# A change to a kernel

A Trainium2 kernel in Tile. Each change is traced through the code before it is run; then its result is given, and at the end why.

## The inputs

From the reference program:

~~~python
D_MODEL = 2048
BATCH = 1
SEQ = 256
DEPTH = 1
ATTN_WIDTH = D_MODEL // 2
HEAD_DIM = 64
N_DIFF_HEADS = ATTN_WIDTH // (2 * HEAD_DIM)
SSM_WIDTH = D_MODEL // 2
SSM_GROUP = 16
N_SSM_GROUPS = SSM_WIDTH // SSM_GROUP
SSM_STATE = 64
D_FF = -(-8 * D_MODEL // (3 * 256)) * 256
IN_COLS = 3 * ATTN_WIDTH + SSM_WIDTH + 2 * D_MODEL
Q_BLOCK = 128
EPS = 1e-6
DT_MIN = 1e-3
DT_MAX = 1e-1
NEG_INF = -1e30
kernel_name = "hybrid_diffattn_s5_gated_block"
_first_inputs = setup_inputs
_narrow_inputs = setup_inputs
~~~

The reference program's inputs, by name, type and shape:

~~~text
x: float32 [1, 256, 2048]
w_in: float32 [1, 2048, 8192]
lambda_q1: float32 [1, 64]
lambda_k1: float32 [1, 64]
lambda_q2: float32 [1, 64]
lambda_k2: float32 [1, 64]
subln_w: float32 [1, 128]
ssm_a_re: float32 [1, 64, 64]
ssm_a_im: float32 [1, 64, 64]
ssm_log_dt: float32 [1, 64]
ssm_b_re: float32 [1, 64, 64, 16]
ssm_b_im: float32 [1, 64, 64, 16]
ssm_c_re: float32 [1, 64, 16, 64]
ssm_c_im: float32 [1, 64, 16, 64]
ssm_d: float32 [1, 64, 16]
w_glu: float32 [1, 1024, 1024]
b_glu: float32 [1, 1024]
w_attn_branch: float32 [1, 1024, 2048]
w_ssm_branch: float32 [1, 1024, 2048]
w_out: float32 [1, 2048, 2048]
norm_mix_pre: float32 [1, 2048]
norm_mix_post: float32 [1, 2048]
w_ffn_gate: float32 [1, 2048, 5632]
w_ffn_up: float32 [1, 2048, 5632]
w_ffn_down: float32 [1, 5632, 2048]
norm_ffn_pre: float32 [1, 2048]
norm_ffn_post: float32 [1, 2048]
~~~

## The kernel

This version passes the check below. Parts that the changes do not touch are left out, as marked.

~~~python
import math
from contextlib import ExitStack
import concourse.bass as bass
import concourse.tile as tile
from concourse import mybir
from concourse.masks import make_identity
from concourse._compat import with_exitstack
F32 = mybir.dt.float32
F32R = mybir.dt.float32r
BF16 = mybir.dt.bfloat16
I32 = mybir.dt.int32
AF = mybir.ActivationFunctionType
ALU = mybir.AluOpType
AX = mybir.AxisListType
PSUM = bass.MemoryType.PSUM
P = 128
S = 256
DM = 2048
DFF = 5632
NH = 8
NG = 8
EPS = 1e-6
LAM_INIT = 0.8 - 0.6 * math.exp(0.0)
SIDE = 1.4
class InOrder:
    def __init__(self, tc, engine, pin):
        self.tc, self.engine, self.pin = tc, engine, pin
    def __getattr__(self, name):
        f = getattr(self.engine, name)
        def call(*a, **kw):
            ins = f(*a, **kw)
            return self.tc.keep_in_program_order(ins) if self.pin[0] else ins
        return call
class Block:
    def __init__(self, name, nk, load, lhs, evac, order=None, pre=None, post=None,
                 budget=0.0, alloc=None, mm=None, ensure=None, before=None):
        self.name, self.nk, self.load, self.lhs, self.evac = name, nk, load, lhs, evac
        self.order, self.pre, self.post, self.budget = order, pre, post, budget
        self.alloc, self.mm, self.ensure = alloc, mm, ensure
        self.before = before or {}
        self.sets, self.pairs = None, {}
def bank_order(nk, head=1, tail=2):
    steps = []
    banks = [(t, c) for t in range(2) for c in range(2)]
    if head:
        steps.append([(k, t, c) for t, c in banks for k in range(head)])
    for k in range(head, nk - tail):
        steps.append([(k, t, c) for t, c in banks])
    if tail:
        steps.append([(k, t, c) for t, c in banks for k in range(nk - tail, nk)])
    return steps
# ... lines 52 to 63 left out
        if tail:
            for c in range(2):
                steps.append([(k, t, c) for k in range(nk - tail, nk)])
    return steps
@with_exitstack
def hybrid_block_kernel(
    ctx: ExitStack,
    tc: tile.TileContext,
    x, w_in, lambda_q1, lambda_k1, lambda_q2, lambda_k2, subln_w,
    ssm_a_re, ssm_a_im, ssm_log_dt, ssm_b_re, ssm_b_im, ssm_c_re, ssm_c_im, ssm_d,
    w_glu, b_glu, w_attn_branch, w_ssm_branch, w_out, norm_mix_pre, norm_mix_post,
    w_ffn_gate, w_ffn_up, w_ffn_down, norm_ffn_pre, norm_ffn_post, out,
):
    nc = tc.nc
    pin = [True]
    V, A, T = (InOrder(tc, e, pin) for e in (nc.vector, nc.scalar, nc.tensor))
    G = nc.gpsimd
    dram = ctx.enter_context(tc.tile_pool(name="dram", bufs=1, space=bass.MemoryType.DRAM))
    stack_u = dram.tile([NG, 2, 3, 32, 2, S], F32, name="stack_u")
    stack_b = dram.tile([NG, 2, 3, 32, 2, 2, P], F32, name="stack_b")
    x, out = x[0], out[0]
    w_in, w_glu, w_wa, w_ws, w_out = w_in[0], w_glu[0], w_attn_branch[0], w_ssm_branch[0], w_out[0]
    w_g, w_u, w_d = w_ffn_gate[0], w_ffn_up[0], w_ffn_down[0]
    const = ctx.enter_context(tc.tile_pool(name="const", bufs=1))
    tpool = ctx.enter_context(tc.tile_pool(name="tpool", bufs=2))
    b8 = ctx.enter_context(tc.tile_pool(name="b8", bufs=6))
    acc_pool = ctx.enter_context(tc.tile_pool(name="acc", bufs=4, space=PSUM))
    side_pool = ctx.enter_context(tc.tile_pool(name="side", bufs=2, space=PSUM))
    ring = ctx.enter_context(tc.tile_pool(name="ring", bufs=1))
    gap = ctx.enter_context(tc.tile_pool(name="gap", bufs=1))
    phase = ctx.enter_context(ExitStack())
    mixp = phase.enter_context(tc.tile_pool(name="mixp", bufs=1))
    late = {}
    uid = [0]
    def nm(s):
        uid[0] += 1
        return f"{s}_{uid[0]}"
    def side():
        return side_pool.tile([P, 512], F32, tag="side", name=nm("side"))
    def side2():
        return side_pool.tile([P, 2, 512], F32, tag="side2", name=nm("side2"), bufs=1)
    cyc = dict(n=0, t=None)
    def side4():
        cyc["n"] += 1
        if cyc["n"] % 4 == 3:
            cyc["t"] = side2()
        return side() if cyc["n"] % 4 in (1, 2) else cyc["t"][:, 1 if cyc["n"] % 4 == 0 else 0, :]
    def big8(dtype=F32, shape=(P, 2048)):
        return b8.tile(list(shape), dtype, tag="b8", name=nm("b8"))
    def small(shape, tag, dtype=F32, bufs=1, pool=None):
        return (pool or mixp).tile(list(shape), dtype, tag=tag, name=nm(tag), bufs=bufs)
    class Scratch:
        def __init__(self, pieces):
            self.t = pieces
            self.at = [0] * len(pieces)
            self.tags = {}
        def tile(self, shape, dtype=F32, tag=None, name=None, bufs=1):
            n = 1
            for d in shape[1:]:
                n *= d
            key = (tag, n)
            if tag is None or key not in self.tags:
                i = next(i for i, a in enumerate(self.at) if a + n <= self.t[i].shape[1])
                self.tags[key] = (i, self.at[i])
                self.at[i] += n
            i, a = self.tags[key]
            v = self.t[i][:shape[0], a:a + n]
            if len(shape) == 3:
                v = v.rearrange("p (a b) -> p a b", a=shape[1])
            return v
    ga = gap.tile([P, 2, 2, 1024], F32, name="ga")
    flat = []
    state = dict(loaded=0, split=0, cap=None, pair=False)
    sums = ga[:, 0].rearrange("p a b -> p (a b)")
    raws, his, los = {}, {}, {}
    def do_load(i):
        blk, k = flat[i]
        if blk.sets:
            kind, kk = blk.sets[k]
            if kind == "D":
                r = ring.tile([P, 1, 1024], F32, tag="raw", name=nm("raw"), bufs=4)
                blk.load(kk, r)
                raws[i] = r[:, 0, :]
            elif kk not in blk.pairs:
                pair = [ga[:, 1, a, :].unsqueeze(1) for a in range(2)]
                for a, r in enumerate(pair):
                    blk.load(kk + a, r)
                blk.pairs[kk] = [r[:, 0, :] for r in pair]
                state["pair"] = True
            return 1
        if late.get("ffn") and i % 8 in (4, 6) and (blk.name != "down" or k >= 8):
            r = big8(shape=(P, 2, 1024))
            blk.load(k, r)
            raws[i], raws[i + 1] = r[:, 0, :], r[:, 1, :]
            return 2
        r = ring.tile([P, 1, 1024], F32, tag="raw", name=nm("raw"), bufs=4)
        blk.load(k, r)
        raws[i] = r[:, 0, :]
        return 1
    def do_split(i):
        blk, k = flat[i]
        if late and i % 5 >= 3:
            h = late["pool"].tile([P, 1024], F32R, tag="hi", name=nm("hi"), bufs=2)
            l = late["pool"].tile([P, 1024], F32R, tag="lo", name=nm("lo"), bufs=2)
        else:
            h = ring.tile([P, 1024], F32R, tag="hi", name=nm("hi"), bufs=3)
            l = ring.tile([P, 1024], F32R, tag="lo", name=nm("lo"), bufs=3)
        if i == 0:
            first_split(h, l, raws.pop(0))
            his[i], los[i] = h, l
            return
        if blk.ensure:
            blk.ensure(k)
        if blk.sets and blk.sets[k][0] != "D":
            kind, kk = blk.sets[k]
            r1, r2 = blk.pairs[kk]
            raw = dict(R2=r2, B1=r1[:, 0:512], T13=sums[:, 0:1024], T24=sums[:, 1024:2048])[kind]
        else:
            raw = raws.pop(i)
        his[i], los[i] = h, l
        h, l = h[:, 0:raw.shape[1]], l[:, 0:raw.shape[1]]
        A.copy(h, raw)
        V.tensor_tensor(l, raw, h.bitcast(F32), op=ALU.subtract)
        if blk.sets and blk.sets[k][0] == "B1":
            do_sums()
            state["pair"] = False
    def do_sums():
        pair = ga[:, 1].rearrange("p a (c n) -> p a c n", c=2)
        b21, b22 = pair[:, 1, 0], pair[:, 1, 1]
        t1, t3, t2, t4 = (sums[:, 512 * n:512 * n + 512] for n in range(4))
        V.tensor_tensor(sums[:, 0:1024].rearrange("p (a n) -> p a n", a=2), pair[:, :, 1], pair[:, 0], op=ALU.subtract)
        V.tensor_tensor(t2, b22, t1, op=ALU.subtract)
        V.tensor_tensor(t4, b21, t2, op=ALU.subtract)
    def ensure(i):
        ahead = min(i + (4 if late else 2 if i else 1), len(flat) - 1)
        hi_i = ahead if state["cap"] is None else min(ahead, state["cap"])
        last = min(ahead + (8 if late.get("ffn") else 4), len(flat) - 1)
        def loads():
            while state["loaded"] <= last:
                blk, k = flat[state["loaded"]]
                if blk.sets and blk.sets[k][0] == "R2" and state["pair"]:
                    break
                state["loaded"] += do_load(state["loaded"])
        loads()
        while state["split"] <= hi_i:
            do_split(state["split"])
            state["split"] += 1
            loads()
    def cap(blk, n, start=False):
        state["cap"] = None if n is None else blk.base + n
        if start:
            pin[0] = True
    def unpin():
        pin[0] = False
    tasks = []
    def pump(budget):
        was, pin[0] = pin[0], False
        while budget > 0 and tasks:
            try:
                r = next(tasks[0][1])
                if r == "switch":
                    tasks.append(tasks.pop(0))
                else:
                    budget -= r
            except StopIteration:
                tasks.pop(0)
        pin[0] = was
        return budget
    carry = [0.0]
    def drain(name):
        while any(n == name for n, _ in tasks):
            try:
                if next(tasks[0][1]) == "switch":
                    tasks.append(tasks.pop(0))
            except StopIteration:
                tasks.pop(0)
    def run_block(blk, base):
        if blk.pre:
            blk.pre()
        accs = blk.alloc() if blk.alloc else {
            (t, c): acc_pool.tile([P, 512], F32, tag="acc", name=nm("acc"))
            for t in range(2) for c in range(2)}
        seen = {}
        total = {}
        for st in blk.order:
            for m in st:
                key = blk.akey(m) if hasattr(blk, "akey") else (m[1], m[2])
                total[key] = total.get(key, 0) + 1
        queued = []
        for n_st, st in enumerate(blk.order):
            if n_st in blk.before:
                blk.before[n_st]()
            ensure(base + max(m[0] for m in st))
            for m in st:
                k, t, c = m
                key = blk.akey(m) if hasattr(blk, "akey") else (t, c)
                n = seen.get(key, 0)
                seen[key] = n + 1
                first, last = n == 0, n + 1 == total[key]
                h, l = his[base + k], los[base + k]
                if base == 0 and k < 3:
                    queued.append((accs[key], blk.lhs(k, t), h, l, slice(c * 512, c * 512 + 512), first, k))
                elif blk.mm:
                    blk.mm(m, accs, h, l, first, last)
                else:
                    xh, xl = blk.lhs(k, t)
                    ps = accs[key]
                    cs = slice(c * 512, c * 512 + 512)
                    T.matmul(ps, xh, h[:, cs], start=first, stop=False)
                    T.matmul(ps, xh, l[:, cs], start=False, stop=False)
                    T.matmul(ps, xl, h[:, cs], start=False, stop=last)
                if last:
                    blk.evac(key, accs)
            queued.sort(key=lambda q: (q[6], q[4].start))
            for n in range(3):
                for ps, x2, h, l, cs, first, _ in queued:
                    T.matmul(ps, x2[n // 2], (l if n == 1 else h)[:, cs], start=first and n == 0, stop=False)
            if base == 0 and st[0][0] == 1:
                pin[0] = False
            queued.clear()
            carry[0] += blk.budget * len(st) / 4.0
# ... lines 285 to 290 left out
    def load_std(w, col):
        def f(k, r):
            nc.sync.dma_start(
                r, w[k * P:(k + r.shape[1]) * P, col:col + 1024].rearrange("(a p) c -> p a c", p=P))
        return f
    ident = const.tile([P, P], F32, name="ident")
    make_identity(nc, ident)
    identb = const.tile([P, P], BF16, name="identb")
    maskb = const.tile([P, P], BF16, name="maskb")
    half = const.tile([P, 4], F32, name="half")
    V.memset(half, -0.5)
    def transpose(dst, src, rows=P):
        T.transpose(dst, src, ident[:rows, :rows])
    xT_h = tpool.tile([P, 16, S], F32R, tag="T16", name="xT_h")
    xT_l = tpool.tile([P, 16, S], F32R, tag="T16", name="xT_l")
    xn = [big8(), big8()]
    wrow = const.tile([16, P], F32, name="wrow")
    A.dma_start(wrow, norm_mix_pre[0].rearrange("(a p) -> a p", p=P))
    prow = const.tile([96, P], F32, name="prow")
# ... lines 310 to 318 left out
    def load_x(cb):
        for t in range(2):
            nc.sync.dma_start(xn[t][:, cb * 512:cb * 512 + 512],
                              x[t * P:(t + 1) * P, cb * 512:cb * 512 + 512])
    def load_x0(cc):
        for t in range(2):
            nc.sync.dma_start(xn[t][:, cc:cc + 256], x[t * P:(t + 1) * P, cc:cc + 256])
    load_x0(0)
    A.activation(const.tile([P, 1], F32, name="pretab"), half[:, :1], AF.Identity)
    warm = big8(BF16, (P, P))
    V.memset(warm, 0.0)
    def warm_up(n):
        for _ in range(n):
            T.matmul(wps[:, :P], warm, warm, start=True, stop=True)
    wps = side()
    warm_up(20)
    wmix = const.tile([P, 16], F32, name="wmix")
# ... lines 336 to 338 left out
    par = const.tile([P, 96], F32, name="par")
    wffn, bglu, dT, are, aim = (par[:, a:b] for a, b in ((0, 16), (16, 24), (24, 32), (32, 64), (64, 96)))
    ssx = const.tile([P, 2, 4], F32, name="ssx")
    def x_transposes(kk):
        ps = side4()
        for j in range(2):
            for t in range(2):
                k = 2 * kk + j
                transpose(ps[:, j * S + t * P:j * S + t * P + P], xn[t][:, k * P:(k + 1) * P])
        return ps
    def x_hi(k, ps):
        c = k % 2 * S
        A.activation(xT_h[:, k, :], ps[:, c:c + S], AF.Identity, scale=wmix[:, k:k + 1])
    def x_lo(k, ps):
        c = k % 2 * S
        V.scalar_tensor_tensor(xT_l[:, k, :], ps[:, c:c + S], wmix[:, k:k + 1],
                               xT_h[:, k, :].bitcast(F32), op0=ALU.mult, op1=ALU.subtract)
    def x_piece(kk):
        ps = x_transposes(kk)
        for k in (2 * kk, 2 * kk + 1):
            x_hi(k, ps)
            x_lo(k, ps)
    def make_rstd(ss, n, tag, inv):
        ms = const.tile([P, n], F32, name=nm(tag + "m"))
        V.tensor_scalar(ms, ss, inv, EPS, op0=ALU.mult, op1=ALU.add)
        r = const.tile([P, n], F32, name=nm(tag))
        G.tensor_tensor(r, ms, half[:, :n], op=ALU.pow)
        return r
    hold = {}
    def x_norm(i):
        if 0 <= i < 8:
            t, cb = i % 2, i // 2
            tc.keep_in_program_order(A.activation(
                small([P, 512], "prob", bufs=2), xn[t][:, cb * 512:cb * 512 + 512], AF.Square,
                accum_out=ssx[:, t, cb:cb + 1]))
        if i == 7:
            tot = const.tile([P, 2], F32, name="ssxt")
            V.tensor_reduce(tot, ssx, axis=AX.X, op=ALU.add)
            hold["rstd"] = make_rstd(tot, 2, "rstdx", 1.0 / DM)
    def dve_exp(dst, src, n, pool):
        M = 12582912.0 + 127.0
        t = {k: pool.tile([P, n], F32, tag=f"ex{k}", name=nm("ex")) for k in "xkrp"}
# ... lines 381 to 390 left out
    def dve_sincos(s_out, c_out, th, n, pool):
        M = 12582912.0
        t = {k: pool.tile([P, n], F32, tag=f"sc{k}", name=nm("sc")) for k in "qnzsca"}
# ... lines 394 to 398 left out
        def trunc(v, bits):
            f = struct.unpack("<I", struct.pack("<f", v))[0]
            f &= ~((1 << (24 - bits)) - 1)
            return struct.unpack("<f", struct.pack("<I", f))[0]
# ... lines 403 to 435 left out
    def prep():
# ... lines 437 to 440 left out
        fl = lambda t_: t_.rearrange("p a b -> p (a b)")
        pp = Scratch([ga.rearrange("p a b c -> p (a b c)"), fl(small([P, 4, S], "sre")), fl(small([P, 4, S], "sim"))])
        braw = [big8(shape=(32, 2048)) for _ in range(2)]
        for ap, r, n in rows:
            G.dma_start(prow[r:r + n, :], ap)
        for t_, ap in zip(braw, (ssm_b_re, ssm_b_im)):
            G.dma_start(t_, ap[0].rearrange("(a g) p h -> a (g p h)", g=2))
        cn = [mixp.tile([P, NG, 64], F32, name=nm("cn")) for _ in range(2)]
        for t_, ap in zip(cn, (ssm_c_re, ssm_c_im)):
            G.dma_start(t_, ap[0].rearrange("(a g) h p -> (g h) a p", g=8))
        ldt = pp.tile([32, 2], F32, name="ldt")
        G.dma_start(ldt, ssm_log_dt[0].rearrange("(a g) -> a g", g=2))
        lamv = pp.tile([P, 4, 64], F32, name="lamv")
        for j, ap in enumerate((lambda_q1, lambda_k1, lambda_q2, lambda_k2)):
            G.dma_start(lamv[:, j, :], ap.broadcast_to([P, 64]))
        subw = const.tile([P, P], F32, name="subw")
# ... lines 457 to 461 left out
        ldx = pp.tile([32, 2, 64], F32, name="ldx")
        V.tensor_copy(ldx, ldt.unsqueeze(2).broadcast_to([32, 2, 64]))
        ps = side()
        transpose(ps[:, :32], ldx.rearrange("a g p -> a (g p)"), 32)
        e_in = pp.tile([P, 34], F32, name="e_in")
        V.tensor_copy(e_in[:, 0:32], ps[:, :32])
        lm = pp.tile([P, 2, 64], F32, name="lm")
        V.tensor_tensor(lm, lamv[:, 0:4:2, :], lamv[:, 1:4:2, :], op=ALU.mult)
        V.tensor_reduce(e_in[:, 32:34], lm, axis=AX.X, op=ALU.add)
        e1 = pp.tile([P, 34], F32, name="e1")
        dve_exp(e1, e_in, 34, pp)
        yield 2.0
        nlam = const.tile([P, 1], F32, name="nlam")
# ... lines 475 to 480 left out
        adt = pp.tile([P, 32], F32, name="adt")
        V.tensor_tensor(adt, are, dt, op=ALU.mult)
        rr = mixp.tile([P, 32], F32, name="rr")
# ... lines 484 to 486 left out
        th = pp.tile([P, 8, 32], F32, name="th")
# ... lines 488 to 491 left out
        sn = pp.tile([P, 8, 32], F32, name="sn")
        cs = pp.tile([P, 8, 32], F32, name="cs")
        fl = lambda t_: t_.rearrange("p a b -> p (a b)")
        yield from dve_sincos(fl(sn), fl(cs), fl(th), 256, pp)
        w = [pp.tile([P, 32], F32, name=nm("cw")) for _ in range(6)]
# ... lines 497 to 521 left out
        bb = [mixp.tile([P, 32, 16], F32, name=nm("bb")) for _ in range(2)]
        bc = lambda c_: c_.unsqueeze(1).broadcast_to([P, 16, 32])
        tmp = [pp.tile([P, 16, 32], F32, name=nm("bt")) for _ in range(2)]
        for o, (c0, c1, op) in enumerate(((cre, cim, ALU.subtract), (cim, cre, ALU.add))):
            V.tensor_tensor(tmp[0], bps[0], bc(c0), op=ALU.mult)
            V.tensor_tensor(tmp[1], bps[1], bc(c1), op=ALU.mult)
# ... lines 528 to 530 left out
        for base, levels in ((0, 4), (4, 3)):
            c_ = mixp.tile([P, 32, 1 << levels], F32, name=nm("tabc"))
            s_ = mixp.tile([P, 32, 1 << levels], F32, name=nm("tabs"))
# ... lines 534 to 539 left out
            t1 = pp.tile([P, 32, 8], F32, tag="tt1", name=nm("tt1"))
            t2 = pp.tile([P, 32, 8], F32, tag="tt2", name=nm("tt2"))
            for l in range(levels):
                n = 1 << l
                pc = cs[:, base + l, :].unsqueeze(2).broadcast_to([P, 32, n])
                ps_ = sn[:, base + l, :].unsqueeze(2).broadcast_to([P, 32, n])
                G.tensor_tensor(t1[:, :, :n], c_[:, :, :n], pc, op=ALU.mult)
                G.tensor_tensor(t2[:, :, :n], s_[:, :, :n], ps_, op=ALU.mult)
# ... lines 548 to 553 left out
        hold.update(bb=bb, tabs=tabs, cn=cn)
        blkB, blkC = [], []
        for i in range(2):
            blkB.append([mixp.tile([P, 4, 32], F32, name=nm("blkB")) for _ in range(2)])
            blkC.append([mixp.tile([P, 4, 32], F32, name=nm("blkC")) for _ in range(2)])
            for t_ in blkB[i] + blkC[i]:
                G.memset(t_, 0.0)
        hold.update(blkC=blkC)
        yield 0.1
        bh, bl = (ga[:, i, :, :].rearrange("p a (c o q) -> p (a c) o q", c=4, o=2) for i in range(2))
        for gg in range(NG // 2):
            ps = side()
# ... lines 566 to 576 left out
            yield 0.7
        for n, t_ in enumerate((bh, bh, bl)):
            for j in range(4):
                nc.sync.dma_start(stack_b[:, j // 2, n, :, j % 2].rearrange("g q o n -> q g o n"), t_[32 * j:32 * j + 32])
                yield 0.2
    def table(hh):
# ... lines 583 to 587 left out
        up = lambda t_: t_[:, :, P:S].rearrange("p j (a b) -> p j a b", b=16)
        lo = lambda t_: t_[:, sl, :].unsqueeze(2).broadcast_to([P, 2, 8, 16])
        hi = lambda t_: t_[:, sl, :].unsqueeze(3).broadcast_to([P, 2, 8, 16])
        G.tensor_tensor(up(tcs), hi(ca), lo(cb), op=ALU.mult)
        G.tensor_tensor(t2, hi(sa), lo(sb), op=ALU.mult)
# ... lines 593 to 597 left out
    def mirror(tcs, tss):
        A.copy(tcs[:, :, 0:P], tcs[:, :, S - 1:P - 1:-1])
        A.mul(tss[:, :, 0:P], tss[:, :, S - 1:P - 1:-1], -1.0)
    def u_parts():
        un = hold["u"]
        uT = big8(shape=(P, 8, S))
        hold["yT"] = uT
        uh, ul = big8(shape=(P, 8, S)), big8(shape=(P, 8, S))
        for kk in range(4):
            ps = side()
            for j in range(2):
                for t in range(2):
                    k = 2 * kk + j
                    transpose(ps[:, j * S + t * P:j * S + t * P + P],
                              un[:, t * 1024 + k * P:t * 1024 + (k + 1) * P])
            ks = slice(2 * kk, 2 * kk + 2)
            fl = lambda t_: t_[:, ks, :].rearrange("p a b -> p (a b)")
            A.copy(fl(uT), ps)
            A.copy(fl(uh).bitcast(F32R), ps)
            V.tensor_tensor(fl(ul), ps, fl(uh), op=ALU.subtract)
            yield 0.6
        for n, t_ in enumerate((uh, ul, uh)):
            for j in range(4):
                nc.sync.dma_start(stack_u[:, j // 2, n, :, j % 2].rearrange("g q n -> q g n"), t_[32 * j:32 * j + 32])
                yield 0.3
    def ssm():
# ... lines 624 to 626 left out
        def finish(g, bC, sre, sim):
            yp = side()
            for o, st in enumerate((sre, sim)):
                for j in range(4):
                    T.matmul(yp[32 * j:32 * j + 32, :S], bC[o][:, j, :], st[:, j, :],
                             start=(o == 0), stop=(o == 1), skip_group_check=True)
            V.scalar_tensor_tensor(uT[:, g, :], uT[:, g, :], dT[:, g:g + 1], yp[:, :S],
                                   op0=ALU.mult, op1=ALU.add)
        def group(g):
            cn, bC = hold["cn"], hold["blkC"][g % 2]
            ps = side()
            for o in range(2):
                cd = small([P, 2, 64], "cdup")
                A.copy(cd, cn[o][:, g, :].unsqueeze(1).broadcast_to([P, 2, 64]))
                transpose(ps[:, o * P:(o + 1) * P], cd.rearrange("p a b -> p (a b)"))
            for o in range(2):
# ... lines 643 to 648 left out
        def fetch(hh):
            g, hf = hh // 2, hh % 2
            got = []
            for st, tag in ((stack_u, "us"), (stack_b, "bs")):
                raw = small([96, 2, S], tag + "f", bufs=1)
                nc.sync.dma_start(raw, st[g, hf].rearrange("s q j n -> (s q) j n" if tag == "us" else "s q j o n -> (s q) j (o n)"))
                t_ = small([96, 2, S], tag, F32R)
                A.copy(t_, raw)
                got.append(t_)
            hold["stack"] = got
        def bu_mm(hf):
            us, bs = hold.pop("stack")
            bu = side2()
            for o in range(2):
                for jj in range(2):
                    T.matmul(bu[:, jj, o * S:(o + 1) * S], bs[:, jj, o * P:(o + 1) * P], us[:, jj, :],
                             start=(o == 0), stop=True, skip_group_check=True)
            return bu
        pend = None
# ... lines 668 to 672 left out
        for hh in range(2 * NG):
# ... lines 674 to 678 left out
            if hh + 1 < 2 * NG:
                nxt = table(hh + 1)
            if hf == 1 and g + 1 < NG:
                yield from group(g + 1)
            tA, tB, tC, tD = (small([P, 2, S], "ss" + n) for n in "ABCD")
# ... lines 684 to 724 left out
        finish(*pend)
        y1h, y1l = big8(F32R, (P, 8, S)), big8(F32R, (P, 8, S))
        hold["y1"] = (y1h, y1l)
        yield 0.4
# ... lines 729 to 731 left out
        tc.keep_in_program_order(A.activation(const.tile([P, 1], F32, name="presig"), half[:, :1], AF.Sigmoid))
# ... lines 733 to 736 left out
    def attn():
        q, k, v = hold["q"], hold["k"], hold["v"]
        yh = big8(F32R, (P, 8, S))
        yl = big8(F32R, (P, 8, S))
        hold["ya"] = (yh, yl)
        live = {}
        def s_qk(h):
            ps = side()
            for i, src in enumerate((q, k)):
                for t in range(2):
                    transpose(ps[:, i * S + t * P:i * S + t * P + P],
                              src[:, t * 1024 + h * P:t * 1024 + (h + 1) * P])
            qk = small([P, 2, S], "qk")
            A.copy(qk.rearrange("p a b -> p (a b)"), ps)
            live["qk", h] = qk
            yield 0.1
        off = (0, 256)
        def s_soft(h):
# ... lines 755 to 757 left out
            for t in range(2):
                n = (t + 1) * P
                for c in range(2):
                    cr = slice(64 * c, 64 * c + 64)
                    T.matmul(sc[t][:, c, :], qk[cr, 0, t * P:(t + 1) * P], qk[cr, 1, 0:n],
                             start=(t == 0), stop=False, skip_group_check=True)
            for t in range(2):
                for c in range(2):
                    T.matmul(sc[t][:, c, t * P:t * P + P], identb, maskb,
                             start=False, stop=(t == 1), skip_group_check=True)
            mx = small([P, 2, 2], "mx", bufs=2)
            for t in range(2):
# ... lines 770 to 784 left out
        def s_a(h):
            p_, sm = live["p", h], live.pop(("sm", h))
            rs = small([P, 2, 2], "rs", bufs=2)
            V.reciprocal(rs, sm)
            V.tensor_tensor(rs[:, :, 1], rs[:, :, 1], hold["nlam"].broadcast_to([P, 2]), op=ALU.mult)
            for t in range(2):
                n = (t + 1) * P
                p0, p1 = (p_[:, off[t] + c * n:off[t] + (c + 1) * n] for c in range(2))
                A.activation(p1, p1, AF.Copy, scale=rs[:, t, 1:2])
                V.scalar_tensor_tensor(p0, p0, rs[:, t, 0:1], p1, op0=ALU.mult, op1=ALU.add)
            yield 0.9
        def s_at(h):
            p_ = live.pop(("p", h))
            ps = side()
            for i, (t, kt) in enumerate(((0, 0), (1, 0), (1, 1))):
                transpose(ps[:, i * P:(i + 1) * P], p_[:, off[t] + kt * P:off[t] + (kt + 1) * P])
            aT = small([P, 384], "aT", bufs=2)
            A.copy(aT, ps[:, :384])
            live["aT", h] = aT
            yield 0.1
        def s_pv(h):
            aT = live.pop(("aT", h))
            ps = side()
            vv = lambda kt: v[:, kt * 1024 + h * P:kt * 1024 + (h + 1) * P]
            T.matmul(ps[:, 0:P], aT[:, 0:P], vv(0), start=True, stop=False, skip_group_check=True)
            T.matmul(ps[:, P:2 * P], aT[:, P:2 * P], vv(0), start=False, stop=False, skip_group_check=True)
            T.matmul(ps[:, P:2 * P], aT[:, 2 * P:3 * P], vv(1), start=False, stop=True, skip_group_check=True)
            ss = small([P, 2], "oss", bufs=2)
            o = small([P, 2, P], "o", bufs=2)
# ... lines 814 to 822 left out
        def s_o(h):
            o, ro = live["o", h]
            for t in range(2):
                V.scalar_tensor_tensor(o[:, t, :], o[:, t, :], ro[:, t:t + 1], hold["subw"],
                                       op0=ALU.mult, op1=ALU.mult)
            yield 0.4
        def s_out(h):
            o, _ = live.pop(("o", h))
            ps = side()
            for t in range(2):
                transpose(ps[:, t * P:(t + 1) * P], o[:, t, :])
            A.copy(yh[:, h, :], ps[:, :S])
            V.tensor_tensor(yl[:, h, :], ps[:, :S], yh[:, h, :].bitcast(F32), op=ALU.subtract)
            yield 0.4
# ... lines 837 to 841 left out
    def lhs_of(th, tl):
        def f(k, t):
            return th[:, k, t * P:(t + 1) * P], tl[:, k, t * P:(t + 1) * P]
        return f
    eng = [0]
    def scaled_copy(dst, src, sc):
        eng[0] += 1
        if eng[0] % 4:
            A.activation(dst, src, AF.Copy, scale=sc)
        else:
            V.tensor_scalar(dst, src, sc, None, op0=ALU.mult)
    def proj_evac(name):
        def f(key, accs):
            t, c = key
            if name not in hold:
                hold[name] = big8()
            scaled_copy(hold[name][:, t * 1024 + c * 512:t * 1024 + c * 512 + 512], accs[key],
                        hold["rstd"][:, t:t + 1])
        return f
    lx = lhs_of(xT_h, xT_l)
    blocks = []
    def add(*a, **kw):
        b = Block(*a, **kw)
        if b.order is None:
            b.order = bank_order(b.nk)
        blocks.append(b)
        return b
    def first_split(h, l, raw):
        ps = x_transposes(0)
        warm_up(8)
        lo, hi = slice(0, 512), slice(512, 1024)
        V.tensor_copy(h[:, lo], raw[:, lo])
        x_hi(0, ps)
        A.copy(h[:, hi], raw[:, hi])
        for cs in (lo, hi):
            V.tensor_tensor(l[:, cs], raw[:, cs], h[:, cs].bitcast(F32), op=ALU.subtract)
        x_lo(0, ps)
        x_hi(1, ps)
        x_lo(1, ps)
    xdone = [1]
    def x_ensure(k):
        while xdone[0] <= min(k // 2, 7):
            x_piece(xdone[0])
            xdone[0] += 1
        x_norm(k - 8)
    def first_load(k, r):
        if k == 0:
            for c in (0, 512):
                nc.sync.dma_start(r[:, 0, c:c + 512], w_in[0:P, 3072 + c:3584 + c])
            load_x0(256)
            return
        load_std(w_in, 3072)(k, r)
        if k in (1, 3, 6):
            load_x((1, 3, 6).index(k) + 1)
    tasks.append(("prep", prep()))
    add("ssm", 16, first_load, lx, proj_evac("u"), budget=1.2, ensure=x_ensure)
    def post_u():
        tasks.insert(0, ("u", u_parts()))
        tasks.append(("s5", ssm()))
# ... lines 901 to 904 left out
    def post_v():
        tasks.append(("attn", attn()))
        hold["switch"] = True
    blocks[-1].post = post_v
    def ga_evac(half_):
        def f(key, accs):
            t, c = key
            scaled_copy(ga[:, t, half_, c * 512:c * 512 + 512], accs[key], hold["rstd"][:, t:t + 1])
        return f
    for hf in range(2):
        add(f"ga{hf}", 16, load_std(w_in, 4096 + 1024 * hf), lx, ga_evac(hf), budget=SIDE)
    def wa_pre():
        drain("attn")
        for t in range(2):
            for hf in range(2):
                A.activation(ga[:, t, hf, :], ga[:, t, hf, :], AF.Sigmoid)
    def lya(k, t):
        yh, yl = hold["ya"]
        return yh[:, k, t * P:(t + 1) * P], yl[:, k, t * P:(t + 1) * P]
    def wa_evac(hf):
        def f(key, accs):
            t, c = key
            d = ga[:, t, hf, c * 512:c * 512 + 512]
            V.tensor_tensor(d, accs[key], d, op=ALU.mult)
        return f
# ... lines 930 to 932 left out
    def gs_evac(half_):
        def f(key, accs):
            t, c = key
            if ("gs", half_) not in hold:
                hold[("gs", half_)] = big8()
            scaled_copy(hold[("gs", half_)][:, t * 1024 + c * 512:t * 1024 + c * 512 + 512], accs[key],
                        hold["rstd"][:, t:t + 1])
        return f
    for hf in range(2):
        add(f"gs{hf}", 16, load_std(w_in, 6144 + 1024 * hf), lx, gs_evac(hf), budget=SIDE)
    def gs_sigmoid(hf):
        for c in (0, 1024):
            g = hold[("gs", hf)][:, c:c + 1024]
            A.activation(g, g, AF.Sigmoid)
    def glu_pre():
        drain("s5")
        phase.close()
        late["pool"] = phase.enter_context(tc.tile_pool(name="late", bufs=1))
        hold["hT"] = late["pool"].tile([P, 44, S], F32, name="hT")
        hold["y2"] = (big8(F32R, (P, 8, S)), big8(F32R, (P, 8, S)))
    def glu_alloc():
        return [acc_pool.tile([P, 512], F32, tag="acc", name=nm("acc")) for _ in range(4)]
    def glu_mm(m, accs, h, l, first, last):
        k, mt, _ = m
        y1h, y1l = hold["y1"]
        ps = accs[mt // 2][:, (mt % 2) * S:(mt % 2) * S + S]
        ws = slice(mt * P, (mt + 1) * P)
        T.matmul(ps, h[:, ws], y1h[:, k, :], start=(first and mt % 2 == 0), stop=False, skip_group_check=True)
        T.matmul(ps, h[:, ws], y1l[:, k, :], start=False, stop=False, skip_group_check=True)
        T.matmul(ps, l[:, ws], y1h[:, k, :], start=False, stop=last, skip_group_check=True)
    def glu_evac(key, accs):
        mt = key[0]
        if mt % 2 == 0:
            return
        ks = slice(mt - 1, mt + 1)
        sg = hold["hT"][:, ks, :]
        for m in (0, 1):
            A.activation(sg[:, m, :], accs[mt // 2][:, m * S:m * S + S], AF.Sigmoid,
# ... lines 971 to 975 left out
    add("glu", 8, load_std(w_glu, 0), None, glu_evac, mm=glu_mm, alloc=glu_alloc, pre=glu_pre,
        order=[[(k, mt, 0) for mt in range(8)] for k in range(6)]
        + [[(k, mt, 0) for mt in (2 * b, 2 * b + 1) for k in (6, 7)] for b in range(4)], budget=0.6,
        before={2: lambda: gs_sigmoid(0), 4: lambda: gs_sigmoid(1), 6: lambda: cap(glu, 10, True)})
    glu = blocks[-1]
    def ly2(k, t):
        yh, yl = hold["y2"]
        return yh[:, k, t * P:(t + 1) * P], yl[:, k, t * P:(t + 1) * P]
    def ws_evac(hf):
        def f(key, accs):
            t, c = key
            g = hold[("gs", hf)][:, t * 1024 + c * 512:t * 1024 + c * 512 + 512]
            d = ga[:, t, hf, c * 512:c * 512 + 512]
            V.tensor_tensor(g, accs[key], g, op=ALU.mult)
            V.tensor_tensor(d, d, g, op=ALU.add)
        return f
    mT = {}
    def m_transpose(hf):
        if not mT:
            mT["h"] = tpool.tile([P, 16, S], F32R, tag="T16", name="mT_h")
            mT["l"] = tpool.tile([P, 16, S], F32R, tag="T16", name="mT_l")
        for kk in range(4):
            ps = side4()
            for j in range(2):
                for t in range(2):
                    cc = (2 * kk + j) * P
                    transpose(ps[:, j * S + t * P:j * S + t * P + P], ga[:, t, hf, cc:cc + P])
            k0 = hf * 8 + 2 * kk
            A.copy(mT["h"][:, k0:k0 + 2, :].rearrange("p a b -> p (a b)"), ps)
            V.tensor_tensor(mT["l"][:, k0:k0 + 2, :].rearrange("p a b -> p (a b)"), ps,
# ... lines 1006 to 1008 left out
    def ws_post(hf):
        def f():
            tasks.append((f"mt{hf}", m_transpose(hf)))
        return f
# ... lines 1013 to 1015 left out
    def lm(k, t):
        return mT["h"][:, k, t * P:(t + 1) * P], mT["l"][:, k, t * P:(t + 1) * P]
    ssm_ = const.tile([P, 2, 4], F32, name="ssm_")
    ssh = const.tile([P, 2, 4], F32, name="ssh")
    hx = []
    wpost = []
    def wo_pre():
        drain("mt0")
        drain("mt1")
        w_ = big8()
        A.dma_start(w_, norm_mix_post.broadcast_to([P, DM]))
        wpost.append(w_)
        for t in range(2):
            h_ = big8()
            A.dma_start(h_, x[t * P:(t + 1) * P, :])
            hx.append(h_)
        hold["mix"] = [big8(), big8()]
        hold["sc"] = big8()
    def wo_square(key, accs, hf):
        t, c = key
        A.activation(hold["sc"][:, 1536:2048], accs[key], AF.Square, accum_out=ssm_[:, t, 2 * hf + c:2 * hf + c + 1])
    def wo_scale(key, accs, hf):
        t, c = key
        cs = slice(hf * 1024 + c * 512, hf * 1024 + c * 512 + 512)
        V.tensor_tensor(hold["mix"][t][:, cs], accs[key], wpost[0][:, cs], op=ALU.mult)
    def wo_evac(hf):
        def f(key, accs):
            if hf == 1 and key == (1, 1):
                def rest():
                    wo_scale((1, 0), accs, 1)
                    wo_square(key, accs, 1)
                    norm_h(1)
# ... lines 1048 to 1051 left out
            wo_square(key, accs, hf)
            if hf == 1 and key[1] == 1:
                norm_h(0)
            if (hf, key) != (1, (1, 0)):
                wo_scale(key, accs, hf)
            if hf == 1 and key[1] == 1:
                h_add(0, 0)
        return f
# ... lines 1060 to 1062 left out
    def norm_h(t):
        tot = const.tile([P, 1], F32, name=nm("mtot"))
        V.tensor_reduce(tot, ssm_[:, t, :], axis=AX.X, op=ALU.add)
        rm[t] = make_rstd(tot, 1, "rstdm", 1.0 / DM)
        if not zT:
            zT["h"] = tpool.tile([P, 16, S], F32R, tag="T16", name="zT_h")
            zT["l"] = tpool.tile([P, 16, S], F32R, tag="T16", name="zT_l")
    def h_add(t, cb):
        cs = slice(cb * 512, cb * 512 + 512)
        V.scalar_tensor_tensor(hx[t][:, cs], hold["mix"][t][:, cs], rm[t], hx[t][:, cs],
                               op0=ALU.mult, op1=ALU.add)
    def zf(t):
        return ga[:, t].rearrange("p a (k n) -> p (a k) n", n=P)
    def sums_of(k, i, n, part):
        if k == 10:
            return hold["cd"][part][:, (6, 7, 14, 15)[i]:(6, 7, 14, 15)[i] + n]
        return hold["cs"][part][:, i:i + n, k // 8]
    def combos(cb):
        if cb == 0:
            cs = big8(F32R, (P, 2, 4, 2, P))
            hold["cs"], hold["cd"] = (cs[:, 0], cs[:, 1]), [big8(F32R, (P, 16, P)) for _ in range(2)]
        z0, z1 = zf(0), zf(1)
        n = 2 if cb else 4
# ... lines 1086 to 1100 left out
    def h_transpose(t, cb):
        ps = side4()
        for j in range(4):
            k = 4 * cb + j
            transpose(ps[:, j * P:(j + 1) * P], hx[t][:, k * P:(k + 1) * P])
        z = zf(t)[:, 4 * cb:4 * cb + 4, :]
        V.tensor_tensor(z, ps.rearrange("p (a b) -> p a b", a=4),
                        wffn[:, 4 * cb:4 * cb + 4].unsqueeze(2).broadcast_to([P, 4, P]), op=ALU.mult)
        zs[t, cb] = z
    def h_split(t, cb, between=None):
        z = zs[t, cb]
        hi, lo = (zT[n][:, 4 * cb:4 * cb + 4, t * P:(t + 1) * P] for n in "hl")
        def split(a, b):
            A.copy(hi[:, a:b, :], z[:, a:b, :])
            V.tensor_tensor(lo[:, a:b, :], z[:, a:b, :], hi[:, a:b, :].bitcast(F32), op=ALU.subtract)
        if cb == 0:
            split(0, 1)
            if between:
                between()
            split(1, 4)
        else:
            split(0, 4)
    def h_piece(t, cb):
        h_transpose(t, cb)
        h_split(t, cb)
    def h_square(t, cb):
        tc.keep_in_program_order(A.activation(
            hold["sc"][:, 1536:2048], hx[t][:, cb * 512:cb * 512 + 512], AF.Square,
            accum_out=ssh[:, t, cb:cb + 1]))
    def norm2():
        tot = const.tile([P, 2], F32, name="ssht")
        V.tensor_reduce(tot, ssh, axis=AX.X, op=ALU.add)
        hold["rstd2"] = make_rstd(tot, 2, "rstdh", 1.0 / DM)
        late["ffn"] = True
    add("wo0", 16, load_std(w_out, 0), lm, wo_evac(0), budget=0.6, pre=wo_pre)
    add("wo1", 16, load_std(w_out, 1024), lm, wo_evac(1), budget=0.6,
        order=token_order(16, tail=3)[:-2] + [[(13, 1, 0), (13, 1, 1)], [(14, 1, 0), (15, 1, 0)],
                                              [(14, 1, 1), (15, 1, 1)]],
        before={12: lambda: cap(wo1, 17, True), 13: lambda: cap(wo1, 17, True), 16: lambda: cap(wo1, 18), 17: lambda: h_transpose(0, 0)})
    wo1 = blocks[-1]
    def lz(k, t):
        return zT["h"][:, k, t * P:(t + 1) * P], zT["l"][:, k, t * P:(t + 1) * P]
    def load_ffn(b):
        def f(k, r):
            for w, c0 in ((w_g, 0), (w_u, 512)):
                nc.sync.dma_start(r[:, :, c0:c0 + 512],
                                  w[k * P:(k + r.shape[1]) * P, b * 512:(b + 1) * 512].rearrange("(a p) c -> p a c", p=P))
        return f
    hid = {}
    wpost2 = []
    def ffn_evac(b):
        def f(key, accs):
            t, c = key
            if c == 0:
                return
            sg = hold["sc"][:, t * 512:t * 512 + 512]
            A.activation(sg, accs[(t, 0)], AF.Silu, scale=hold["rstd2"][:, t:t + 1])
            V.scalar_tensor_tensor(sg, accs[(t, 1)], hold["rstd2"][:, t:t + 1], sg,
                                   op0=ALU.mult, op1=ALU.mult)
            hid[(b, t)] = sg
            if t == 1:
                tasks.append((f"hid{b}", hid_t(b)))
        return f
    def hid_t(b):
        for t in range(2):
            ps = side()
            sg = hid.pop((b, t))
            for j in range(4):
                transpose(ps[:, j * P:(j + 1) * P], sg[:, j * P:(j + 1) * P])
            A.copy(hold["hT"][:, 4 * b:4 * b + 4, t * P:(t + 1) * P], ps.rearrange("p (j q) -> p j q", j=4))
            yield 0.5
    NB = DFF // 512
    add("ffn0", 16, load_ffn(0), lz, ffn_evac(0), budget=0.6)
    blocks[-1].order = token_order(16, head=4)[:8] + bank_order(16)[4:]
    ffn0 = blocks[-1]
    quad = lambda k: [(kind, k) for kind in ("R2", "B1", "T13", "T24")]
    plain = lambda *ks: [("D", k) for k in ks]
    SETS = (plain(0, 1, 2, 3) + quad(6) + plain(4, 5) + quad(10) + plain(8, 9) + quad(14)
            + plain(12, 13))
    USES = dict(D=(("P4", 0), ("P5", 1), ("P2", 0), ("P3", 1)), R2=(("P2", 0), ("P3", 1)), B1=(("P1", 0),),
                T13=(("P7", 1), ("P5", 0)), T24=(("P6", 0), ("P4", 1)))
    def s_mm(m, accs, h, l, first, last):
        n, key, c = m
        kind, k = SETS[n]
        (ch, cl), (dh, dl) = hold["cs"], hold["cd"]
        z = lambda k_, t: tuple(zT[i][:, k_, t * P:(t + 1) * P] for i in "hl")
        if kind == "D":
            xh, xl = dict(P4=z(k, 1), P5=z(k, 1), P2=z(k, 0), P3=(dh[:, k], dl[:, k]))[key]
        elif key in ("P1", "P2", "P4"):
            xh, xl = dict(P1=z(k, 0), P2=z(k + 1, 0), P4=z(k + 1, 1))[key]
        else:
            i = dict(P7=0, P5=1, P6=2, P3=3)[key]
            xh, xl = (sums_of(k, i, 1, part)[:, 0] for part in (0, 1))
        ps, sl = accs[key], slice(c * 512, c * 512 + 512)
        T.matmul(ps, xh, h[:, sl], start=first, stop=False)
        T.matmul(ps, xh, l[:, sl], start=False, stop=False)
        T.matmul(ps, xl, h[:, sl], start=False, stop=last)
    def s_alloc(b):
        def f():
            wide = side2()
            acc = lambda: acc_pool.tile([P, 512], F32, tag="acc", name=nm("acc"))
            d = {}
            if b % 2:
                for key in ("P4", "P5", "P2", "P3"):
                    d[key] = acc()
                d["P1"], d["P6"], d["P7"] = side(), wide[:, 0, :], wide[:, 1, :]
            else:
                d["P4"], d["P5"], d["P2"] = wide[:, 0, :], wide[:, 1, :], side()
                for key in ("P1", "P6", "P7", "P3"):
                    d[key] = acc()
            return d
        return f
    def s_evac(b):
        def f(key, accs):
            s0, s1, X, Y = (hold["sc"][:, 512 * n:512 * n + 512] for n in range(4))
            plus = lambda o, a, k_: V.tensor_tensor(o, a, accs[k_], op=ALU.add)
            def gated(t, g, u):
                A.activation(g, g, AF.Silu, scale=hold["rstd2"][:, t:t + 1])
                V.scalar_tensor_tensor(g, u, hold["rstd2"][:, t:t + 1], g, op0=ALU.mult, op1=ALU.mult)
                hid[(b, t)] = g
            if key == "P1":
                A.copy(s0, accs["P1"])
            elif key == "P6":
                plus(X, s0, "P6")
                plus(Y, X, "P7")
            elif key == "P4":
                plus(s1, Y, "P4")
            elif key == "P5":
                plus(X, X, "P5")
                plus(Y, Y, "P5")
                gated(1, s1, Y)
            elif key == "P2":
                plus(s0, s0, "P2")
            elif key == "P3":
                plus(X, X, "P3")
                gated(0, s0, X)
                tasks.append((f"hid{b}", hid_t(b)))
        return f
    every = [[(n, key, c) for key, c in USES[kind]] for n, (kind, _) in enumerate(SETS)]
    s_order = [st[:3] for st in every[:3]] + [[st[3] for st in every[:3]]] + every[3:-2]
    s_order.append([st[i] for i in range(4) for st in every[-2:]])
    for b in range(1, NB):
        add(f"ffn{b}", len(SETS), load_ffn(b), None, s_evac(b), budget=0.6, mm=s_mm, alloc=s_alloc(b), order=s_order)
        blocks[-1].sets = SETS
        blocks[-1].akey = lambda m: m[1]
    def steps(*fs):
        def f():
            for g, *a in fs:
                g(*a)
        return f
    ffn0.before = {
        0: steps((cap, wo1, 19)), 3: steps((h_piece, 1, 0)),
        4: steps((cap, wo1, 20), (h_add, 0, 1)),
# ... lines 1254 to 1265 left out
    def down_ensure(ci):
        if ci % 2:
            return
        k = ci // 2
        hh = small([P, S], "hTh", F32R, bufs=3, pool=late["pool"])
        hl = small([P, S], "hTl", F32R, bufs=3, pool=late["pool"])
        A.copy(hh, hold["hT"][:, k, :])
        V.tensor_tensor(hl, hold["hT"][:, k, :], hh.bitcast(F32), op=ALU.subtract)
        hs[k] = (hh, hl)
    def ldn(ci, t):
        hh, hl = hs[ci // 2]
        return hh[:, t * P:(t + 1) * P], hl[:, t * P:(t + 1) * P]
    def load_dn(ci, r):
        k, c0, n = ci // 2, ci % 2 * 1024, r.shape[1]
        nc.sync.dma_start(r.rearrange("p a c -> p (a c)"), w_d[k * P:(k + 1) * P, c0:c0 + 1024 * n])
    def dn_alloc():
        d = {}
        wide = side2()
        for t in range(2):
            for c in range(4):
                if c < 2:
                    d[(t, c)] = acc_pool.tile([P, 512], F32, tag="acc", name=nm("acc"))
                else:
                    d[(t, c)] = side() if t == 1 else wide[:, c - 2, :]
        return d
    ssf = const.tile([P, 2, 4], F32, name="ssf")
    def dn_evac(key, accs):
        t, c = key
        if key == (0, 0):
            hold["f"] = [tpool.tile([P, DM], F32, tag="T16", name=nm("f")) for _ in range(2)]
            pin[0] = True
        if key == (0, 2):
            return
# ... lines 1299 to 1301 left out
        if c == 3:
            tot = const.tile([P, 1], F32, name=nm("ftot"))
# ... lines 1304 to 1317 left out
    def dn_finish(t, c0, n, eng=None):
        f, r, cs = hold["f"][t], hold["rf", t], slice(c0, c0 + n)
        if eng:
            A.activation(f[:, cs], f[:, cs], AF.Copy, scale=r)
            eng.tensor_tensor(hx[t][:, cs], f[:, cs], hx[t][:, cs], op=ALU.add)
        else:
            V.scalar_tensor_tensor(hx[t][:, cs], f[:, cs], r, hx[t][:, cs], op0=ALU.mult, op1=ALU.add)
        nc.sync.dma_start(out[t * P:(t + 1) * P, cs], hx[t][:, cs])
# ... lines 1326 to 1333 left out
    def dn_pre():
        for b in range(NB):
            drain(f"hid{b}")
    def dn_weights():
        w_ = big8()
        A.dma_start(w_, norm_ffn_post.broadcast_to([P, DM]))
        wpost2.append(w_)
# ... lines 1341 to 1349 left out
_INS = ['x', 'w_in', 'lambda_q1', 'lambda_k1', 'lambda_q2', 'lambda_k2', 'subln_w',
# ... lines 1351 to 1353 left out
_OUTS = [((1, 256, 2048), 'float32')]
def kernel(**inputs):
# ... lines 1356 to 1359 left out
    from concourse.bass_utils import run_bass_kernel_spmd as _run
    nc = _bacc.Bacc("TRN2", target_bir_lowering=False, num_devices=1)
    arrays, args = {}, []
    for name in _INS:
        a = _np.ascontiguousarray(inputs[name])
        arrays[f"in_{name}_dram"] = a
        args.append(nc.dram_tensor(f"in_{name}_dram", a.shape, _mybir.dt.from_np(a.dtype), kind="ExternalInput").ap())
    for i, (shape, dtype) in enumerate(_OUTS):
        dt = _mybir.dt.from_np(_np.dtype(dtype))
        args.append(nc.dram_tensor(f"out_{i}_dram", shape, dt, kind="ExternalOutput").ap())
    with _tile.TileContext(nc, schedule_with_timeline_sim=True) as tc:
        hybrid_block_kernel(tc, *args)
    r = _run(nc, [arrays], core_ids=[0])
# ... lines 1373 to 1375 left out
~~~

## The check

Each version is built for the chip and then run in the instruction-level simulator with its race detector on. The run must end, and the outputs must be finite and agree with the reference within bounds. A version can fail by a data race, a semaphore race, a deadlock, NaN or inf, wrong values, a read of memory that it has not written, or a refusal by the build. The simulator fills memory that was never written with NaN and refuses most reads of bytes that still belong to an earlier tile. Tile gives a tile its slot at its first write; tiles of one tag take their slots in the order in which the code first writes them, while other ready work may be reordered; a deadlock over slots is found when the kernel is built.

## Change 1, to the kernel above

~~~diff
--- before.py
+++ after.py
@@ -145,11 +145,11 @@
                 blk.load(kk, r)
                 raws[i] = r[:, 0, :]
             elif kk not in blk.pairs:
-                pair = [ga[:, 1, a, :].unsqueeze(1) for a in range(2)]
-                for a, r in enumerate(pair):
-                    blk.load(kk + a, r)
-                blk.pairs[kk] = [r[:, 0, :] for r in pair]
-                state["pair"] = True
+                both = big8(shape=(P, 2, 1024)) if kk == 10 else ga[:, 1]
+                for a in range(2):
+                    blk.load(kk + a, both[:, a, :].unsqueeze(1))
+                blk.pairs[kk] = (both[:, 0, :], both[:, 1, :], both)
+                state["pair"] = state["pair"] or kk != 10
             return 1
         if late.get("ffn") and i % 8 in (4, 6) and (blk.name != "down" or k >= 8):
             r = big8(shape=(P, 2, 1024))
@@ -176,7 +176,7 @@
             blk.ensure(k)
         if blk.sets and blk.sets[k][0] != "D":
             kind, kk = blk.sets[k]
-            r1, r2 = blk.pairs[kk]
+            r1, r2, both = blk.pairs[kk]
             raw = dict(R2=r2, B1=r1[:, 0:512], T13=sums[:, 0:1024], T24=sums[:, 1024:2048])[kind]
         else:
             raw = raws.pop(i)
@@ -185,10 +185,10 @@
         A.copy(h, raw)
         V.tensor_tensor(l, raw, h.bitcast(F32), op=ALU.subtract)
         if blk.sets and blk.sets[k][0] == "B1":
-            do_sums()
-            state["pair"] = False
-    def do_sums():
-        pair = ga[:, 1].rearrange("p a (c n) -> p a c n", c=2)
+            do_sums(both)
+            state["pair"] = state["pair"] and kk == 10
+    def do_sums(both):
+        pair = both.rearrange("p a (c n) -> p a c n", c=2)
         b21, b22 = pair[:, 1, 0], pair[:, 1, 1]
         t1, t3, t2, t4 = (sums[:, 512 * n:512 * n + 512] for n in range(4))
         V.tensor_tensor(sums[:, 0:1024].rearrange("p (a n) -> p a n", a=2), pair[:, :, 1], pair[:, 0], op=ALU.subtract)
@@ -201,7 +201,7 @@
         def loads():
             while state["loaded"] <= last:
                 blk, k = flat[state["loaded"]]
-                if blk.sets and blk.sets[k][0] == "R2" and state["pair"]:
+                if blk.sets and blk.sets[k][0] == "R2" and state["pair"] and blk.sets[k][1] != 10:
                     break
                 state["loaded"] += do_load(state["loaded"])
         loads()
@@ -1175,7 +1175,7 @@
     ffn0 = blocks[-1]
     quad = lambda k: [(kind, k) for kind in ("R2", "B1", "T13", "T24")]
     plain = lambda *ks: [("D", k) for k in ks]
-    SETS = (plain(0, 1, 2, 3) + quad(6) + plain(4, 5) + quad(10) + plain(8, 9) + quad(14)
+    SETS = (plain(0, 1, 2) + quad(6) + plain(3, 4, 5) + quad(10) + plain(8, 9) + quad(14)
             + plain(12, 13))
     USES = dict(D=(("P4", 0), ("P5", 1), ("P2", 0), ("P3", 1)), R2=(("P2", 0), ("P3", 1)), B1=(("P1", 0),),
                 T13=(("P7", 1), ("P5", 0)), T24=(("P6", 0), ("P4", 1)))
~~~

### Trace

1. The diff, hunk by hunk.
 - `do_load`: for `kk == 10` the two weight rows go into a new `big8(shape=(P, 2, 1024))` tile (pool `b8`, tag `"b8"`). Quads 6 and 14 keep `ga[:, 1]`. `blk.pairs[kk]` becomes a triple, and `state["pair"]` is set only when `kk != 10`.
 - `do_split`: unpacks the triple.
 - `do_split` after B1: calls `do_sums(both)`, and clears `state["pair"]` unless `kk == 10`.
 - `do_sums`: takes its pair view from `both`; still writes `sums`, which is `ga[:, 0]`.
 - `loads`: the gate on `state["pair"]` no longer stops the R2 of quad 10.
 - `SETS`: D(3) moves behind quad 6. No PSUM tile and no hand-written semaphore changes.

2. `SETS` indices. Before: D 0..3 at n=0..3, quad 6 at 4..7, D 4,5 at 8,9, quad 10 at 10..13, D 8,9 at 14,15, quad 14 at 16..19, D 12,13 at 20,21. After: D 0..2 at 0..2, quad 6 at 3..6, D 3,4,5 at 7..9, and the rest as before. The length stays 22. `s_order` slices `every[:3]` and takes `st[3]`; n=0,1,2 are still D entries with four uses. `every[3]` is now R2 with two uses, taken whole by `every[3:-2]`. `first` and `last` come from counts in `run_block`, so each accumulator still starts and stops once. The last quad and the final D entries keep their places, so the evacuation order P1, P6, P4, P5, P2, P3 holds.

3. Shapes. `both[:, a, :].unsqueeze(1)` is [P, 1, 1024]; `load_ffn` reads `r.shape[1]` = 1 and fills columns 0..511 and 512..1023. `both.rearrange("p a (c n) -> p a c n", c=2)` is [P, 2, 2, 512] for either source. All are F32 in SBUF with partition start 0, so the Vector operands keep one start quadrant. R2 and B1 use `both[:, 1, :]` and `both[:, 0, 0:512]`, both written by the two loads.

4. The flag. Quad 6 loads: flag True. Its B1 split: `True and False`, so False. Quad 10 loads without setting it. If quad 14 loads before quad 10's B1 split, the flag is True and survives, since `kk == 10`. Quad 14's B1 clears it. The next block's quad 6 still waits on the flag at trace time. Overwriting `sums` for the next quad comes after the T13 and T24 splits of the earlier one in trace order, so Tile's tracking orders it.

5. Question: does the earlier place of quad 6 let its DMA overwrite `ga[:, 1]` while it still holds `zf(1)`? `last` reaches i+12 with `late["ffn"]` set, i+8 without. In ffn1 the load is thus traced at ffn0's k=7 at the earliest and at k=11 at the latest. Step 11 of ffn0's order is k=7 and step 15 is k=11. The `before` entries that run the remaining `h_piece`, `combos` and `norm2` calls are in lines 1254 to 1265, which are left out, as is most of `combos`. This stays open and cannot be settled from the printed lines.

6. Question: is there a slot for the new `big8`? `b8` has `bufs=6`, and all `big8` tiles carry tag `"b8"`. A [P, 2, 1024] F32 tile fills one slot of 2048 words. Live `b8` tiles while the ffn blocks with sets run:
 - `hx`: two tiles from `wo_pre`, read by `dn_finish` in the down block. Two slots.
 - `hold["sc"]`: one tile from `wo_pre`; `s_evac` writes and reads it in every block ffn1..ffn10. Three.
 - `hold["cs"]`: one `big8(F32R, (P, 2, 4, 2, P))`, made in `combos(0)`; `s_mm` reads it through `sums_of` for k=6 and k=14. Four.
 - `hold["cd"]`: two `big8(F32R, (P, 16, P))`; `s_mm` reads them as `dh`, `dl` for D entries and through `sums_of` for k=10. Six.
 The older tiles `wpost` and `hold["mix"]` are finished once the `h_add` calls are done; those three slots go to `cs` and the two `cd`.

7. Could one of the six be released in between? `NB` = 5632 // 512 = 11, so blocks run b=1..10. `cs` and `cd` are read last in ffn10. `sc` is written there too, and `hid_t(10)` reads it afterwards. `hx` lasts to the output. None is re-created per block: `combos` allocates only when `cb == 0`, and its lists go into `hold` for every block. So six slots are held continuously from `combos(1)` to the end of ffn10's work.

8. Could the passing code already use a seventh here? The other `big8` in `do_load` comes after `return 1` of the `blk.sets` branch, so ffn1..ffn10 never reach it. It serves down with `k >= 8`. `dn_weights` creates a tile for the down block. The passing code streams the D rows from `ring` and the pairs through `ga[:, 1]`, which fits exactly six.

9. Run the new request. In ffn1, n=10 gives `kk == 10`, not in `blk.pairs`, so a `big8` tile is made; its first write is the DMA of w_g row block 10. If `combos(1)` is written before it, six slots are taken and this DMA must wait for a release. If it were written first, then `cs` or `cd` would queue behind it, but ffn2 would ask again at its own n=10 with `cs`, `cd`, `sc` and `hx` all live. Each block has its own `pairs` dict, so ten such requests are made.

10. Follow the wait. The DMA needs a slot. The earliest candidates are `cs` and `cd`, released after all their readers, which include ffn10's matmuls. `sc` waits for ffn10's evacuation, and `hx` for the down block. ffn10 comes after the requesting block on the in-order TensorE stream, and its accumulators follow that block's accumulators. The requesting block's R2, B1, T13 and T24 matmuls need `h` and `l` split from the pair that this DMA brings. So the release waits for the matmuls, they wait for the split, the split for the DMA, and the DMA for the release. Reordering other ready work does not free any of the six.

11. Could the finding turn into a space refusal? The pool's size is unchanged: still six slots and no new tag. So the failure is a cycle over slots, not a missing allocation.

12. Weighing: the cycle of step 10 holds for every schedule, because seven `b8` tiles must be live with six slots, and it is met when the build schedules the kernel. The possible overwrite of `zf(1)` in step 5 is unsettled, and would show only in a run that never starts. The forecast is a deadlock over the `b8` slots, found by the build.

Verdict before the run: it deadlocks (chance of passing: 4 in 100).

### Result

The version deadlocked.

~~~text
DeadlockException: Deadlock detected!
Tile b8_1214_6383 (needed by I-6384, InstDMACopy from kernel.py::1146) is waiting for a slot of tag 'b8' of pool 'b8' (bufs=6); all of that tag's slots are held by b8_1042_5353, b8_1043_5355, b8_1046_5359, b8_1187_6181, b8_1188_6182, b8_1189_6183.
Tile hTh_1876_10018 (needed by I-10020, InstTensorCopy from kernel.py::31) is waiting for a slot of tag 'hTh' of pool 'late' (bufs=3); all of that tag's slots are held by hTh_1845_9884, hTh_1852_9912, hTh_1868_9978.
Tile raw_1251_6597 (needed by I-6598, InstDMACopy from kernel.py::1146) is waiting for a slot of tag 'raw' of pool 'ring' (bufs=4); all of that tag's slots are held by raw_1231_6471, raw_1234_6496, raw_1245_6559, raw_1248_6578.
If the tiles on a line above must be live at the same time, raise bufs= for their tag or give some of them another tag.
  line 1370, in kernel: with _tile.TileContext(nc, schedule_with_timeline_sim=True) as tc:
~~~

## Trying a fix

Step 10 found this fault: `b8_1214_6383`, whose DMA is line 1146, `load_ffn`, is quad 10's pair, and the six holders on that line are the tiles of step 6. The repair tried here holds two weight rows outside tag `b8`; two tiles of the existing `raw` ring do so without more space, once `do_sums` takes rows singly. For step 5, ffn1's quad 6 keeps its earlier load point.

~~~diff
--- before.py
+++ after.py
@@ -146,8 +146,11 @@
                 raws[i] = r[:, 0, :]
             elif kk not in blk.pairs:
-                both = big8(shape=(P, 2, 1024)) if kk == 10 else ga[:, 1]
-                for a in range(2):
-                    blk.load(kk + a, both[:, a, :].unsqueeze(1))
-                blk.pairs[kk] = (both[:, 0, :], both[:, 1, :], both)
+                if kk == 10:
+                    pair = [ring.tile([P, 1, 1024], F32, tag="raw", name=nm("raw"), bufs=4) for _ in range(2)]
+                else:
+                    pair = [ga[:, 1, a, :].unsqueeze(1) for a in range(2)]
+                for a, r in enumerate(pair):
+                    blk.load(kk + a, r)
+                blk.pairs[kk] = [r[:, 0, :] for r in pair]
                 state["pair"] = state["pair"] or kk != 10
             return 1
@@ -177,5 +180,5 @@
         if blk.sets and blk.sets[k][0] != "D":
             kind, kk = blk.sets[k]
-            r1, r2, both = blk.pairs[kk]
+            r1, r2 = blk.pairs[kk]
             raw = dict(R2=r2, B1=r1[:, 0:512], T13=sums[:, 0:1024], T24=sums[:, 1024:2048])[kind]
         else:
@@ -186,11 +189,12 @@
         V.tensor_tensor(l, raw, h.bitcast(F32), op=ALU.subtract)
         if blk.sets and blk.sets[k][0] == "B1":
-            do_sums(both)
+            do_sums(r1, r2)
             state["pair"] = state["pair"] and kk == 10
-    def do_sums(both):
-        pair = both.rearrange("p a (c n) -> p a c n", c=2)
-        b21, b22 = pair[:, 1, 0], pair[:, 1, 1]
+    def do_sums(r1, r2):
+        b11, b12 = r1[:, 0:512], r1[:, 512:1024]
+        b21, b22 = r2[:, 0:512], r2[:, 512:1024]
         t1, t3, t2, t4 = (sums[:, 512 * n:512 * n + 512] for n in range(4))
-        V.tensor_tensor(sums[:, 0:1024].rearrange("p (a n) -> p a n", a=2), pair[:, :, 1], pair[:, 0], op=ALU.subtract)
+        V.tensor_tensor(t1, b12, b11, op=ALU.subtract)
+        V.tensor_tensor(t3, b22, b12, op=ALU.subtract)
         V.tensor_tensor(t2, b22, t1, op=ALU.subtract)
         V.tensor_tensor(t4, b21, t2, op=ALU.subtract)
@@ -203,4 +207,6 @@
                 blk, k = flat[state["loaded"]]
                 if blk.sets and blk.sets[k][0] == "R2" and state["pair"] and blk.sets[k][1] != 10:
+                    break
+                if blk.name == "ffn1" and blk.sets[k] == ("R2", 6) and state["loaded"] >= last:
                     break
                 state["loaded"] += do_load(state["loaded"])
~~~

The ffn blocks with sets ask for no `b8` tile again. A `raw` slot of quad 10 is released by its R2 and B1 splits and `do_sums`, none of which needs a later load, so the ring can advance, and the space total is unchanged. The two single subtractions give the same `t1` and `t3`. ffn1's first pair load is traced in the step where the passing version had it, after the same uses of `zf(1)`. The left-out `before` entries remain the main risk. Chance of passing: 85 in 100.

The patched version passed the check.

The run confirms the patched version as a whole, which was not run on a chip. The patch cures the slot fault. Quad 10's pair now takes two of the four `raw` slots that the D rows also use. The `ffn1` break is a precaution about left-out `before` lines; it never fires, since `last` is never the index of that block's quad 6 load. Raising `b8` to `bufs=7` would take 8 KiB more per partition, untested.

## Why change 1 failed

The rule that decides the case, stated by the message, is that a new `b8` tile cannot be written while all six of the tag's slots are held, until one of them is released. Before the change, quad 10 used the fixed `ga[:, 1]`, so the ffn blocks with sets requested no `b8` tile and six slots were enough.

On a chip. The build stops while the instructions are being ordered, so no program exists and nothing reaches a chip.

The trace in hindsight. The forecast was right. Steps 6 to 10 decided it, and their count of six held slots agrees with the message and the code.

Step 5 left the overwrite of `zf(1)` open because the `before` entries and most of `combos` are left out. The patched version keeps the moved `SETS`, and its break never fires, so its pass bears on that question. Step 7 does not say where `sc` is written last, because parts of the down block are left out; the cycle does not need it, since `s_evac` already uses `sc` in ffn10.

To carry over. When a change moves a buffer from a fixed tile into a shared tag, list every tile of that tag that holds a slot at the new first write and whose release waits for work that needs the new tile. If they already fill all `bufs` slots, the build deadlocks.
